# A change to a kernel

A Trainium2 kernel in raw Bass. Each change is traced through the code before it is run; then its result is given, and at the end why.

## The inputs

From the reference program:

~~~python
D_MODEL = 1024
BATCH = 1
SEQ = 512
DEPTH = 1
MIX_WIDTH = D_MODEL
ATT_WIDTH = MIX_WIDTH // 2
RWKV_WIDTH = MIX_WIDTH - ATT_WIDTH
HD_ATT = 64
H_ATT = ATT_WIDTH // HD_ATT
HD_RWKV = 64
H_RWKV = RWKV_WIDTH // HD_RWKV
Q_LORA = 256
KV_LATENT = 128
IDX_HEADS = 8
IDX_DIM = 64
TOPK_MAX = 256
Q_BLOCK = 128
NUM_BUCKETS = 32
MAX_DISTANCE = 128
DECAY_LORA = 64
AAA_LORA = 64
GATE_LORA = 160
GN_EPS = 64e-5
ATT_COLS = Q_LORA + KV_LATENT + IDX_DIM + IDX_HEADS
RWKV_COLS = 3 * RWKV_WIDTH + DECAY_LORA + AAA_LORA + GATE_LORA
IN_COLS = ATT_COLS + RWKV_COLS
D_FF = -(-8 * D_MODEL // 768) * 256
NORM_EPS = 1e-6
DEPTH_2 = 2
CHUNK = 64
RMS_EPS = 1e-6
D_FF_2 = 2816
POOL_WINDOWS = (2, 4, 8, 16)
POOL_GROUP = D_MODEL // 8
POOL_WIDTH = POOL_GROUP * len(POOL_WINDOWS)
FOX_HEADS = 8
FOX_HEAD_DIM = D_MODEL // (2 * FOX_HEADS)
FOX_WIDTH = FOX_HEADS * FOX_HEAD_DIM
AB_IN = POOL_WIDTH + 3 * FOX_WIDTH + FOX_HEADS
AB_MIX = POOL_WIDTH + FOX_WIDTH
MLA_HEADS = 16
MLA_V = 64
def setup_inputs(seed=0):
    out = dict(first_inputs(seed))
    for name, value in second_inputs(seed + 1).items():
        if name != "x":
            out[name + "_2"] = value
    return out
def setup_inputs(seed=0):
    import zlib
    import numpy as np
    out = dict(_drawn_inputs(seed))
    spreads = {}
    factors = {'mix_post_norm': 2.98,
     'ffn_post_norm': 3.696,
     'q_norm': 4.289,
     'kv_norm': 4.446,
     'idx_k_norm': 4.831,
     'w_decay_up': 8.0,
     'a0': 3.581,
     'k_k': 8.0,
     'k_a': 3.007,
     'ln_x_gain': 4.314,
     'ln_x_bias': 8.0,
     'mla_q_norm_2': 8.0,
     'mla_kv_norm_2': 8.0}
    for name, (base, spread) in spreads.items():
        noise = np.random.default_rng([zlib.crc32(name.encode()), seed]).standard_normal(out[name].shape)
        drawn = base * np.exp(spread * noise) if base else spread * noise
        out[name] = __import__('jax').numpy.asarray(drawn.astype(out[name].dtype))
    for name, factor in factors.items():
        out[name] = (out[name] * factor).astype(out[name].dtype)
    return out
~~~

## The kernel

This version passes the check below. Parts that the changes do not touch are left out, as marked.

~~~python
import math
from contextlib import ExitStack
import numpy as np
import concourse.bass as bass
from concourse import mybir
F32 = mybir.dt.float32
F32R = mybir.dt.float32r
I32 = mybir.dt.int32
ALU = mybir.AluOpType
ACT = mybir.ActivationFunctionType
AX = mybir.AxisListType
P = 128
T = 512
D = 1024
KD = D // P
F = 2816
KF = F // P
HD = 64
TB = T // P
# ... lines 20 to 46 left out
    at, out = base, {}
# ... lines 48 to 64 left out
    def add(self, name, count, src, marks=2, split=True):
# ... lines 66 to 83 left out
class Core:
    def __init__(self, nc, ctx, io, plan):
        self.nc, self.ctx, self.io, self.plan = nc, ctx, io, plan
        sb = lambda name, shape, dt=F32: ctx.enter_context(nc.sbuf_tensor(name, shape, dt))
# ... lines 88 to 96 left out
        self.bank = [ctx.enter_context(nc.psum_tensor(f"bank{i}", [P, 512], F32)) for i in range(8)]
# ... lines 98 to 102 left out
    def k(self, name):
        a, b = CONST[name]
        return self.const[:, a:b]
# ... lines 106 to 122 left out
class SumOfSquares:
    def __init__(self, K, st, tag, src, dst, bank):
        self.K, self.src, self.dst, self.bank = K, src, dst, bank
        self.s_sq, self.s_add, self.s_sum = st.sems(f"{tag}_squared", f"{tag}_added", f"{tag}_summed")
# ... lines 127 to 138 left out
        K, d = self.K, self.dst
# ... lines 140 to 147 left out
        K = self.K
        K.nc.scalar.activation(K.warm[:, :], K.k("eps")[:, 0:1], ACT.Sqrt)
class Rstd:
    def __init__(self, K, st, tag, bank, out, width, sums=None):
        self.K, self.bank, self.out, self.width, self.sums = K, bank, out, width, sums
        self.col = st.sb(f"{tag}_root", [P, TB])
        self.value = K.bank[out][:, :]
        self.s_root, self.s_inv, self.s_out = st.sems(f"{tag}_root", f"{tag}_inverse", f"{tag}_spread")
    def root(self, act):
        K = self.K
        if self.sums:
            act.wait_ge(self.sums.s_sum, 1)
        K.nc.scalar.activation(self.col[:, :], K.bank[self.bank][:, 0:TB], ACT.Sqrt, bias=K.k("eps")[:, 0:1],
                               scale=1.0 / self.width).then_inc(self.s_root, 1)
# ... lines 162 to 165 left out
        K = self.K
# ... lines 167 to 173 left out
class Split:
    PERIOD = 12
    def __init__(self, K, st, norm=None):
        self.K, self.nc, self.norm = K, K.nc, norm
        if norm:
            self.s_h, = st.sems("normed")
# ... lines 180 to 187 left out
        self.s_hh, self.s_hl, self.s_hl2 = st.sems("feat_high", "feat_low_even", "feat_low_odd")
    def high(self, act, name, r, t=0, words=SLOT):
        K, s = self.K, self.K.plan.segments[name]
# ... lines 191 to 196 left out
        self.nc.scalar.copy(self.wh[:, n % 2, 0:words], K.ring[:, n % RING, 0:words]).then_inc(K.high_done, 1)
    def low(self, dve, name, r, t=0, words=SLOT):
        K, s = self.K, self.K.plan.segments[name]
# ... lines 200 to 203 left out
    def chunk(self, pe, name, r, width, t=0):
        K, s = self.K, self.K.plan.segments[name]
# ... lines 206 to 225 left out
    def features_scalar(self, act):
        K = self.K
        if self.norm:
            for k in range(KD):
                act.wait_ge(self.s_h, k + 1)
                self.nc.scalar.copy(self.hh[:, k, :], K.h[:, k, :]).then_inc(self.s_hh, 1)
    def normed_vector(self, dve):
        K, v = self.K, self.nc.vector
        gain, shift = self.norm
        dve.wait_ge(self.rstd.s_out, 1)
        for k in range(KD):
            ins = v.scalar_tensor_tensor(K.h[:, k, :], K.x[:, k, :], gain(k), self.rstd.value, ALU.mult, ALU.mult)
            if shift:
                dve.drain()
                ins = v.tensor_scalar(K.h[:, k, :], K.h[:, k, :], shift(k), None, ALU.add)
            ins.then_inc(self.s_h, 1)
# ... lines 242 to 261 left out
    def feature(self, pe, k, wait, cols=slice(0, T)):
# ... lines 263 to 266 left out
    last, n = None, 0
# ... lines 268 to 275 left out
        last = pe.matmul(out, al, bh, start=False, stop=stop and cur is None)
# ... lines 277 to 279 left out
        last = pe.matmul(out, a, b, start=start and n == 0, stop=stop and n == len(pairs) - 1)
    return last
def stage(K, name):
    st = ExitStack()
# ... lines 284 to 293 left out
    st.sem = sem
    st.sb = lambda n, shape, dt=F32: st.enter_context(nc.sbuf_tensor(f"{name}_{n}", shape, dt))
    st.sems = lambda *ns: [sem(n) for n in ns]
    return st
def start_stage(K, xin_rows):
    nc, io = K.nc, K.io
    with stage(K, "start") as st:
        rows = st.sb("rows", [P, 2, P])
        xin = st.sb("xin", [P, TB, D])
        s_const, s_x, s_zero, s_turned, s_copied = st.sems("const", "x", "zero", "turned", "copied")
        s_rows, st.n_rows = st.sems("rows_a", "rows_b"), [0, 0]
# ... lines 305 to 313 left out
        with nc.Block() as block:
# ... lines 315 to 328 left out
            def _(dve):
                nc.vector.memset(rows[:, :, :], 0.0).then_inc(s_zero, 1)
# ... lines 331 to 337 left out
            def _(pe):
                pe.wait_ge(s_const, 16)
                pe.wait_ge(s_rows[0], 16 * st.n_rows[0])
                pe.transpose(K.bank[0][:, 0:N_A], rows[0:N_A, 0, :], K.k("ident")[0:N_A, 0:N_A]).then_inc(s_turned, 1)
                pe.wait_ge(s_rows[1], 16 * st.n_rows[1])
                pe.transpose(K.bank[1][:, 0:N_B], rows[0:N_B, 1, :], K.k("ident")[0:N_B, 0:N_B]).then_inc(s_turned, 1)
                pe.wait_ge(s_x, 16 * TB)
# ... lines 345 to 373 left out
class Modulation:
    def __init__(self, K, st, name, first):
        self.K, self.nc, self.name, self.first = K, K.nc, name, first
        self.seg = K.plan.segments[name]
        self.row = st.sb("row", [1, 2, WC])
        self.s_silu, self.s_row, self.s_turned = st.sems("silu_c", "row_out", "row_turned")
# ... lines 380 to 388 left out
        K = self.K
# ... lines 390 to 407 left out
        K = self.K
        self.nc.scalar.activation(K.coef[:, 0:8], K.par[:, COL["c"]:COL["c"] + 8], ACT.Silu).then_inc(self.s_silu, 1)
    def scalar(self, act):
        K = self.K
# ... lines 412 to 416 left out
        K, v, mod, coef = self.K, self.nc.vector, self.K.mod, self.K.coef
# ... lines 418 to 454 left out
        K.sum_bank = nxt.bank
def norm_stage(K, name, jobs, carry=False, loads=None):
    nc = K.nc
    with stage(K, name) as st:
        sq = st.sb("sq", [P, sum(len(job[0]) for job in jobs), T])
        s_w, = st.sems("written")
        sums, rstds, at = [], [], 0
        for j, (tiles, width, _) in enumerate(jobs):
# ... lines 463 to 466 left out
        with nc.Block() as block:
# ... lines 468 to 472 left out
            def _(act):
# ... lines 474 to 478 left out
                if carry:
                    for k in range(KD):
                        act.wait_ge(s_w, k + 1)
# ... lines 482 to 496 left out
            def _(dve):
# ... lines 498 to 501 left out
                for r, (tiles, _, write) in zip(rstds, jobs):
                    dve.wait_ge(r.s_out, 1)
                    for i in range(len(tiles)):
                        write(i, r.value, dve).then_inc(s_w, 1)
# ... lines 506 to 513 left out
    norm_stage(K, name, [(tiles_of(K.h), D, write)], carry=True)
# ... lines 515 to 526 left out
def ffn_stage(K, name, residual, norm):
# ... lines 528 to 530 left out
    with stage(K, name) as st:
        S = Split(K, st, norm)
        ah, al = st.sb("act_hi", [P, 8, T], F32R), st.sb("act_lo", [P, 8, T], F32R)
        g, a = st.sb("silu", [P, 2, T]), st.sb("act", [P, 2, T])
        s_silu, s_act, s_al, s_free = st.sems("silu", "act", "act_low", "out_read")
# ... lines 536 to 659 left out
def linear_stage(K, name, tiles, banks=8, scalar=lambda t: t % 2 == 1, extra=None, src=None, norm=None, carry=False):
# ... lines 661 to 663 left out
    with stage(K, name) as st:
        S = Split(K, st, norm)
        s_v, s_s = st.sems("vector_out", "scalar_out")
        nxt = SumOfSquares(K, st, "next", tiles_of(K.x), tiles_of(K.h), 7) if carry else None
        mine = [scalar(t) for t in range(len(tiles))]
        if "sems" in extra:
            extra["sems"](st)
# ... lines 671 to 677 left out
        with nc.Block() as block:
# ... lines 679 to 698 left out
            def evacuate(e, side, split):
                for n, (seg, j, words, members) in enumerate(chunks):
# ... lines 701 to 703 left out
                    for t in members:
                        if mine[t] == side:
                            e.wait_ge(K.tiles_done, plan.tile(seg, j, tiles[t][2]))
                            shape = tiles[t][5]
                            ins = tiles[t][6](K.bank[t % banks][0:shape[0], 0:shape[1]], "scalar" if side else "vector")
                            ins.then_inc(s_s if side else s_v, 1)
# ... lines 710 to 746 left out
def feature_pairs(c0, rows=P):
    return lambda S, pe, w, wait: (((w[0][:, k, c0:c0 + rows], w[1][:, k, c0:c0 + rows]), S.feature(pe, k, wait))
                                   for k in range(KD))
def token_pairs(b):
    return lambda S, pe, w, wait: ((S.feature(pe, k, wait, slice(b * P, (b + 1) * P)), (w[0][:, k, :], w[1][:, k, :]))
# ... lines 752 to 758 left out
    tiles = [(name, n // 2, n % 2, WC, feature_pairs((n % 2) * P), (P, T), evac(n), SLOT) for n in range(KD)]
    if residual:
        linear_stage(K, name, tiles, banks=7, scalar=lambda t: False, src=y, carry=True)
    else:
        linear_stage(K, name, tiles, src=y)
def finish_stage(K):
    nc = K.nc
    with stage(K, "finish") as st:
        out = st.sb("out", [P, TB, D])
        s_h, s_t, s_cv, s_ca, s_d = st.sems("normed", "turned", "copied_vector", "copied_scalar", "stored")
        R = Rstd(K, st, "norm", K.sum_bank, 7, D)
        with nc.Block() as block:
            @block.scalar
            def _(act):
                R.root(act)
                for half in range(2):
                    act.wait_ge(s_t, 4 * half + 4)
                    for t in (1, 3):
                        nc.scalar.copy(out[:, t, half * 512:half * 512 + 512], K.bank[2 * t + half][:, :]).then_inc(s_ca, 1)
# ... lines 778 to 798 left out
            def _(sp):
# ... lines 800 to 804 left out
                sp.wait_ge(s_d, 16 * 2 * TB)
def in_proj_stage(K, M, norm):
# ... lines 807 to 809 left out
    def shifted(t, rows, mu, dst):
        def go(bank, engine):
            nc.vector.wait_ge(box["part_done"], t - 2)
            return nc.vector.scalar_tensor_tensor(dst, bank, K.coef[0:rows, 40 + mu:41 + mu],
                                                  box["part"][0:rows, t % 2, 0:T], ALU.mult, ALU.add)
        return go
    tiles = [("in_q", 0, m, WC, feature_pairs(m * P), (P, T), copier(nc, M.cq[:, m, :]), SLOT) for m in range(2)]
# ... lines 817 to 821 left out
    for n, (seg, m, width, rows, dst) in enumerate((("in_lora", 0, WC, P, M.wa), ("in_lora", 1, WC, P, M.g), ("in_lora2", 0, 32, 32, M.g2))):
        tiles.append((seg, 0, m, width, feature_pairs(m * P, rows), (rows, T), shifted(15 + n, rows, 12 + n, dst[0:rows, :]), KD * width))
        mus.append(12 + n)
    def sems(st):
        box["wik"], box["wiw"] = st.sb("wik", [P, KD, 2 * IDX_D]), st.sb("wiw", [P, KD, 8])
        box["part"] = st.sb("part", [P, 2, T + 1])
        box["w"], box["side"], box["part_done"], box["zero"] = st.sems("side_in", "side", "part", "zero")
        box["evac"] = None
# ... lines 830 to 833 left out
    def tensor(pe):
        pe.wait_ge(box["w"], 48)
        product(pe, K.bank[6][:, :], [(box["wik"][:, k, :], K.h[:, k, :]) for k in range(KD)]).then_inc(box["side"], 1)
        for b in range(TB):
# ... lines 838 to 844 left out
    def helper(e, t, bank):
        seg, j, m, _, _, shape, _, _ = tiles[t]
        if mus[t] is None:
# ... lines 848 to 860 left out
    linear_stage(K, "inproj", tiles, banks=6, scalar=lambda t: False,
                 extra={"sems": sems, "box": box, "sync": sync, "tensor": tensor, "before": before, "helper": helper, "vector": vector}, norm=norm)
# ... lines 863 to 872 left out
def dsa_prep_stage(K, A, M):
    nc, io = K.nc, K.io
    with stage(K, "dsaprep") as st:
# ... lines 876 to 880 left out
        far = nc.dram_tensor("bias_by_distance", (8, 640), F32, kind="Internal").ap()
        s_rev, s_far, s_sh, s_pe, s_ev = st.sems("rev", "far", "sh", "pe", "ev")
# ... lines 883 to 885 left out
        idt = K.k("ident")
        put([(K.bank[0][0:8, :], rb[:, :], bucket[:, 0:512])], lambda: nc.scalar.copy(rev[:, 0:512], K.bank[0][0:8, :]))
        put([(K.bank[1][0:8, 0:128], rb[:, :], bucket[:, 512:640])],
            lambda: nc.scalar.activation(rev[:, 512:640], K.bank[1][0:8, 0:128], ACT.Copy, bias=-BIG, scale=0.0))
        n_rev = len(steps)
        put([(K.bank[2][:, n * P:(n + 1) * P], wuk[:, n * P:(n + 1) * P], None) for n in range(4)],
            lambda: nc.scalar.copy(wukt[:, :, :].rearrange("p a b -> p (a b)"), K.bank[2][:, :]))
        n_ukt = len(steps)
        put([(K.bank[3][:, b * P:(b + 1) * P], M.ckv[:, b * P:(b + 1) * P], None) for b in range(4)],
            lambda: nc.scalar.copy(A.ckvt[:, :, :].rearrange("p a b -> p (a b)"), K.bank[3][:, :]))
        for n in range(4):
            b = (4 + n) % 8
            put([(K.bank[b][:, :], wuq[:, k, n * P:(n + 1) * P], M.cq[:, k, :]) for k in range(2)],
                lambda n=n, b=b: nc.scalar.copy(q[:, n, :], K.bank[b][:, :]))
        n_q = len(steps)
        for n in range(4):
            put([(K.bank[n][:, :], wiq[:, k, n * P:(n + 1) * P], M.cq[:, k, :]) for k in range(2)],
                lambda n=n: nc.scalar.copy(A.iq[:, n, :], K.bank[n][:, :]))
        for h in range(8):
            r, b = slice((h % 2) * 64, (h % 2) * 64 + 64), (4 + h) % 8
            put([(K.bank[b][:, :], wukt[r, h // 2, :], q[r, h // 2, :])],
                lambda h=h, b=b: nc.scalar.mul(A.qa[:, h, :], K.bank[b][:, :], HD ** -0.5))
        n_flip = len(steps)
        for h in range(8):
            b = (4 + h) % 8
            put([(K.bank[b][:, :], K.k("flip"), shifted[:, h, :])],
                lambda h=h, b=b: nc.scalar.copy(A.bias[:, h, :], K.bank[b][:, :]))
        with nc.Block() as block:
            @block.sync
            def _(sp):
                sp.wait_ge(s_ev, n_rev)
# ... lines 917 to 920 left out
            def _(pe):
                pe.wait_ge(K.dsa_bias_in, 32)
                for n, (mms, _) in enumerate(steps):
# ... lines 924 to 928 left out
                    if need > 0:
                        pe.wait_ge(s_ev, need)
                    for m, (out, a, b) in enumerate(mms):
                        if b is None:
# ... lines 933 to 935 left out
                    last.then_inc(s_pe, 1)
            @block.scalar
            def _(act):
                for n, (_, evac) in enumerate(steps):
                    act.wait_ge(s_pe, n + 1)
                    evac().then_inc(s_ev, 1)
def topk_stage(K, A, M):
    nc = K.nc
    with stage(K, "topk") as st:
# ... lines 945 to 947 left out
        s_pe, s_relu, s_acc, s_done, s_mask = st.sems("dots", "relu", "acc", "scored", "masked")
        mod = Modulation(K, st, "mod3", 24)
        with nc.Block() as block:
# ... lines 951 to 954 left out
            def _(pe):
                for i in range(1, TB):
                    n = (i + 1) * P
                    for h in range(8):
                        m = (i - 1) * 8 + h
                        r = slice((h % 2) * 64, (h % 2) * 64 + 64)
                        if m >= 4:
                            pe.wait_ge(s_relu, m - 3)
                        pe.matmul(K.bank[m % 4][:, 0:n], A.iq[r, h // 2, i * P:(i + 1) * P], M.ik[r, 0:n],
                                  start=True, stop=True).then_inc(s_pe, 1)
                mod.tensor(pe)
            @block.scalar
            def _(act):
                for m in range(24):
                    n = (m // 8 + 2) * P
                    act.wait_ge(s_pe, m + 1)
# ... lines 971 to 975 left out
            def _(pool):
                for i in range(1, TB):
# ... lines 978 to 982 left out
            def _(dve):
                for m in range(24):
# ... lines 985 to 988 left out
                    if h == 0:
                        ins = nc.vector.tensor_scalar(acc, relu[:, m % 2, 0:n], w, None, ALU.mult)
                    else:
                        ins = nc.vector.scalar_tensor_tensor(acc, relu[:, m % 2, 0:n], w, acc, ALU.mult, ALU.add)
                    ins.then_inc(s_acc, 1)
                    if h == 7:
                        dve.drain()
                        dve.sem_inc(s_done, 1)
                    else:
                        dve.drain()
                for i in range(1, TB):
                    n = (i + 1) * P
                    buf = sc[:, i - 1, 0:n]
                    dve.wait_ge(s_mask, i)
                    for _ in range(TOPK // 8):
                        nc.vector.max(top[:, :], buf)
                        dve.drain()
                        nc.vector.match_replace(buf, top[:, :], buf, TAKEN)
# ... lines 1007 to 1013 stand in the diff
    shared = vw == 64
    with stage(K, name) as st:
        S = st.sb("S", [P, 6, T])
        pt = st.sb("pt", [P, 4, T])
        bm = st.sb("bm", [P, 4, T]) if prep else None
        stat = st.sb("stat", [P, 3, 4, 2])
        s_score, s_bm, s_biased, s_exp, s_norm, s_turned, s_pt, s_pv, s_out = st.sems(
            "scored", "bias_made", "biased", "exp", "normed", "turned", "probs_out", "pv", "out")
        lo = lambda h: (h % 2) * 64 if shared else 0
        width = lambda n: (items[n][1] + 1) * P
        with nc.Block() as block:
            @block.sync
            def _(sp):
                pass
            @block.tensor
            def _(pe):
                for j in range(NP + 3):
                    if j < NP:
                        if j >= 2:
# ... lines 1033 to 1039 stand in the diff
                            if m >= 2:
                                pe.wait_ge(s_pt, m - 1)
                            for s in range(items[m][1] + 1):
                                last = pe.transpose(K.bank[4 + m % 2][:, s * P:(s + 1) * P], S[:, m % 6, s * P:(s + 1) * P], K.k("ident"))
                            last.then_inc(s_turned, 1)
                    if j >= 3:
                        g = j - 3
                        pe.wait_ge(s_pt, 2 * g + 2)
                        if g >= 2 if shared else g >= 1:
                            pe.wait_ge(s_out, g - 1 if shared else 2 * g)
                        pair = (2 * g, 2 * g + 1)
                        blocks = items[2 * g][1] + 1
                        if shared:
                            for s in range(blocks):
                                for m in pair:
                                    h = items[m][0]
                                    last = pe.matmul(K.bank[6 + g % 2][lo(h):lo(h) + vw, 0:P], v(h, s), pt[:, m % 4, s * P:(s + 1) * P],
                                                     start=s == 0, stop=s == blocks - 1)
                            last.then_inc(s_pv, 1)
                        else:
                            for m in pair:
                                product(pe, K.bank[6 + m % 2][:, 0:P], [(v(items[m][0], s), pt[:, m % 4, s * P:(s + 1) * P])
                                                                        for s in range(blocks)]).then_inc(s_pv, 1)
            @block.gpsimd
            def _(pool):
                if prep:
                    for n, (h, i) in enumerate(items):
                        if n >= 4:
                            pool.wait_ge(s_biased, n // 2 - 1)
                        prep(pool, bm[:, n % 4, 0:width(n)], h, i).then_inc(s_bm, 1)
            @block.vector
            def _(dve):
                for j in range(NP + 1):
                    if j < NP:
                        at = stat[:, j % 3]
                        for n in (2 * j, 2 * j + 1):
                            h, i = items[n]
                            w = width(n)
                            dve.wait_ge(s_score, n + 1)
                            if prep:
# ... lines 1080 to 1082 left out
                            table = bm[:, n % 4, 0:w] if prep else bias(h, i)
# ... lines 1084 to 1087 left out
                    if j >= 1:
                        g = j - 1
                        at = stat[:, g % 3]
                        dve.wait_ge(s_exp, 2 * g + 2)
                        nc.vector.reciprocal(at[:, 3, :], at[:, 2, :])
                        dve.drain()
                        for m in (2 * g, 2 * g + 1):
                            w = width(m)
                            nc.vector.tensor_scalar(S[:, m % 6, 0:w], S[:, m % 6, 0:w], at[:, 3, m % 2:m % 2 + 1], None, ALU.mult).then_inc(s_norm, 1)
            @block.scalar
            def _(act):
                for j in range(NP + 3):
                    if j < NP:
                        act.wait_ge(s_biased, j + 1)
                        at = stat[:, j % 3]
                        for n in (2 * j, 2 * j + 1):
                            w = width(n)
                            nc.scalar.activation(S[:, n % 6, 0:w], S[:, n % 6, 0:w], ACT.Exp, bias=at[:, 1, n % 2:n % 2 + 1], scale=1.0,
                                                 accum_out=at[:, 2, n % 2:n % 2 + 1]).then_inc(s_exp, 1)
                    if 2 <= j <= NP + 1:
                        for m in (2 * j - 4, 2 * j - 3):
                            w = width(m)
# ... lines 1110 to 1112 left out
                            nc.scalar.copy(pt[:, m % 4, 0:w], K.bank[4 + m % 2][:, 0:w]).then_inc(s_pt, 1)
                    if j >= 3:
                        g = j - 3
                        h, i = items[2 * g]
                        if shared:
                            act.wait_ge(s_pv, g + 1)
                            nc.scalar.copy(dest(h, i), K.bank[6 + g % 2][:, 0:P]).then_inc(s_out, 1)
                        else:
                            for m in (2 * g, 2 * g + 1):
                                h, i = items[m]
                                act.wait_ge(s_pv, m + 1)
                                nc.scalar.copy(dest(h, i), K.bank[6 + m % 2][:, 0:P]).then_inc(s_out, 1)
def value_stage(K, A, y):
    nc = K.nc
    with stage(K, "value") as st:
        s_pe, = st.sems("pe")
        with nc.Block() as block:
            @block.tensor
            def _(pe):
                for h in range(8):
                    pe.matmul(K.bank[h // 2][(h % 2) * 64:(h % 2) * 64 + 64, :], A.wuv[:, h, :], A.o[:, h, :],
                              start=True, stop=True).then_inc(s_pe, 1)
            @block.vector
            def _(dve):
                for n in range(4):
                    dve.wait_ge(s_pe, 2 * n + 2)
# ... lines 1139 to 1141 left out
def mixer1(K, norm):
    nc = K.nc
    with ExitStack() as st:
        sb = lambda n, shape: st.enter_context(nc.sbuf_tensor(n, shape, F32))
# ... lines 1146 to 1153 left out
        with ExitStack() as as_:
# ... lines 1155 to 1157 left out
            A.iq, A.ckvt, A.bias = ab("iq", [P, 4, T]), ab("ckvt", [P, TB, P]), ab("bias", [P, 8, T])
# ... lines 1159 to 1166 left out
            def prep(pool, out, h, i):
                w = (i + 1) * P
                table = A.bias[:, h, 384 - i * P:384 - i * P + w]
                if i == 0:
                    return nc.gpsimd.tensor_copy(out, table)
                return nc.gpsimd.tensor_tensor(out, table, A.mask[:, i - 1, 0:w], ALU.add)
            attention_stage(K, "dsa", 8, P, lambda h, i: A.qa[:, h, i * P:(i + 1) * P], lambda h, w: M.ckv[:, 0:w],
                            lambda h, s: A.ckvt[:, s, :], P, lambda h, i: A.o[:, h, i * P:(i + 1) * P], prep=prep)
            value_stage(K, A, y)
        out_stage(K, "out1", lambda k: y[:, k, :], False)
def rwkv_prep_stage(K, M, R, p):
# ... lines 1178 to 1182 left out
    with stage(K, f"rprep{p}") as st:
        s_w, s_lora, s_dots, s_sig, s_kk, s_sq, s_norm, s_root, s_l, s_exp, s_bd, s_zero = st.sems(
            "w", "lora", "dots", "sigmoid", "kk", "square", "norm", "root", "logs", "exp", "scaled", "zero")
        mod = Modulation(K, st, f"mod2_{p}", 16 + 2 * p)
        with nc.Block() as block:
            @block.sync
            def _(sp):
                if p == 0:
                    sp.dma_start(R.wl[0:64, :], io["w_decay_up"][0]).then_inc(s_w, 16)
                    sp.dma_start(R.wl[64:128, :], io["w_aaa_up"][0]).then_inc(s_w, 16)
                K.stream(sp, K.plan.end(f"mod2_{p}") + RING)
            @block.tensor
            def _(pe):
                if p == 0:
                    pe.wait_ge(s_w, 32)
# ... lines 1198 to 1204 left out
            def _(act):
# ... lines 1206 to 1210 left out
                nc.scalar.activation(lw, K.bank[0][:, :], ACT.Sigmoid, bias=K.p("w0", p)).then_inc(s_sig, 1)
                act.wait_ge(s_dots, 2)
                nc.scalar.activation(a, K.bank[1][:, :], ACT.Sigmoid, bias=K.p("a0", p)).then_inc(s_sig, 1)
# ... lines 1214 to 1218 left out
                nc.scalar.activation(eA, eA, ACT.Exp).then_inc(s_exp, 1)
                nc.scalar.activation(eN, L, ACT.Exp, scale=-1.0).then_inc(s_exp, 1)
                nc.scalar.activation(eC, eC, ACT.Exp).then_inc(s_exp, 1)
                nc.scalar.activation(R.eP[:, :], L, ACT.Exp).then_inc(s_exp, 1)
                mod.scalar(act)
            @block.gpsimd
            def _(pool):
# ... lines 1226 to 1230 left out
                for hh in range(2):
                    q = slice(64 * hh, 64 * hh + 64)
                    nc.gpsimd.tensor_copy(R.bd[q, 5, :, q], chunks(v)[q])
                pool.wait_ge(s_bd, 1)
                pool.wait_ge(s_exp, 3)
                for hh in range(2):
                    q = slice(64 * hh, 64 * hh + 64)
# ... lines 1238 to 1240 left out
            def _(dve):
# ... lines 1242 to 1266 left out
                dve.wait_ge(s_exp, 1)
                for n, (x, e) in enumerate(((kk, eA), (a, eN), (k, eN))):
                    if n == 1:
                        dve.wait_ge(s_exp, 2)
# ... lines 1271 to 1273 left out
                dve.wait_ge(s_exp, 4)
                nc.vector.tensor_tensor(R.rt[:, :], r, R.eP[:, :], ALU.mult)
                mod.vector(dve)
def rwkv_chunk_stage(K, R, p, yout):
# ... lines 1278 to 1281 left out
    with stage(K, f"rchunk{p}") as st:
# ... lines 1283 to 1287 left out
                st.sb(f"{n}{g}", [P, 4, P]) for n in ("at", "akt", "nt", "t", "tt", "x", "rbk"))
            G.append(B)
        S = st.sb("state", [P, 2, P])
        s_pe, s_dve, s_act, s_sp, s_sv = st.sems("products", "vector_out", "scalar_out", "state_product", "state")
# ... lines 1292 to 1296 left out
        def group_steps(g):
# ... lines 1298 to 1329 left out
            for m, (n, dst) in enumerate(turns):
                extra.append((g, turn(n, b0 + 3), [("act", lambda dst=dst: a.copy(flat(dst), bank(3)))]))
            extra.append((g, full(lambda c: bd(BD_K, c), lambda c: bd(BD_A, c), b0 + 3),
                [("dve", lambda: v.tensor_tensor(B.akt[:, :, :], bank3(3), wide(K.k("strict")), ALU.mult))]))
            up = K.k("upto").unsqueeze(1).broadcast_to([P, 8, C])
# ... lines 1335 to 1337 left out
            extra.append((g, full(sl(B.akt), sl(B.vt), b0 + 3), [("act", lambda: a.copy(flat(B.akt), bank(3)))]))
            for s in LEVELS[1:]:
# ... lines 1340 to 1345 left out
                ev = [("dve", lambda: v.tensor_tensor(B.TT[:, :, :], bank3(2), B.TT[:, :, :], ALU.add))]
                if not last:
                    mms = full(sl(B.TT), sl(B.X), b0 + 1) + mms
                    ev = [("dve", lambda: v.tensor_tensor(B.T[:, :, :], bank3(1), B.T[:, :, :], ALU.add))] + ev
# ... lines 1350 to 1353 left out
            put(full(sl(B.TT), sl(B.at), b0), [("act", lambda: a.copy(flat(B.X), bank(0)))])
            put(full(sl(B.TT), sl(B.akt), b0 + 1), [("act", lambda: a.copy(flat(B.T), bank(1)))])
# ... lines 1356 to 1365 left out
            put(full(sl(B.bht), sl(takv), b0, P, 0, (sl(B.kht), sl(B.vt))),
                [("act", lambda: a.copy(R.Z[:, 4 * g:4 * g + 4, :].rearrange("p a b -> p (a b)"), bank(0)))])
            put(full(sl(takv), rb, b0 + 1, C, 0, (sl(B.vt), rk)),
                [("act", lambda: a.copy(sp4(R.Y), bank3(1)[:, :, 0:C]))])
            return out
        one, two = group_steps(0), group_steps(1)
        for x, z in zip(one, two):
# ... lines 1373 to 1376 left out
        with nc.Block() as block:
# ... lines 1378 to 1381 left out
            def _(pe):
                for n, (g, mms, _) in enumerate(steps):
# ... lines 1384 to 1389 left out
                    for out, l, r, start, stop in mms:
                        if r is None:
# ... lines 1392 to 1394 left out
                    last.then_inc(s_pe, 1)
# ... lines 1396 to 1404 left out
            def _(dve):
                for n, (g, _, evacs) in enumerate(steps):
                    if n_dve[n]:
                        dve.wait_ge(s_pe, n + 1)
# ... lines 1409 to 1423 left out
            def _(act):
                for n, (g, _, evacs) in enumerate(steps):
                    if n_act[n]:
                        act.wait_ge(s_pe, n + 1)
# ... lines 1428 to 1430 left out
def rwkv_finish_stage(K, M, y):
    nc, io = K.nc, K.io
    with stage(K, "rfin") as st:
# ... lines 1434 to 1437 left out
        s_w, s_mean, s_yc, s_sq, s_var, s_root, s_rk, s_bonus, s_done = st.sems(
            "w", "mean", "centred", "square", "var", "root", "rk", "bonus", "done")
        with nc.Block() as block:
            @block.sync
            def _(sp):
                sp.dma_start(wg[:, :], io["w_gate_up"][0, 0:P, :]).then_inc(s_w, 16)
                sp.dma_start(wg2[:, :], io["w_gate_up"][0, P:P + 32, :]).then_inc(s_w, 16)
            @block.tensor
            def _(pe):
                pe.wait_ge(s_w, 32)
# ... lines 1448 to 1459 left out
            def _(act):
                for p in range(4):
# ... lines 1462 to 1467 left out
                    nc.scalar.activation(rs[:, p % 2, :], K.bank[4 * (p % 2) + 3][:, :], ACT.Sqrt, bias=K.k("eps")[:, 1:2],
# ... lines 1469 to 1489 left out
def rwkv(K, M, y):
    nc = K.nc
    with ExitStack() as st:
        sb = lambda n, shape: st.enter_context(nc.sbuf_tensor(n, shape, F32))
        R = Bag()
# ... lines 1495 to 1506 left out
def ab_in_stage(K, B, norm):
    nc, io = K.nc, K.io
    tiles = []
# ... lines 1510 to 1513 left out
    for j in range(2):
        for b in range(TB):
# ... lines 1516 to 1518 left out
    def sems(st):
        box["w"], box["pe"] = st.sems("wf", "f")
    def sync(sp):
        sp.dma_start(wf[:, :, :], io["ab_w_in_2"][0].rearrange("(k p) n -> p k n", p=P)[:, :, AB_F:AB_F + 8]).then_inc(box["w"], 16)
    def tensor(pe):
        pe.wait_ge(box["w"], 16)
        product(pe, K.bank[7][0:8, :], [(wf[:, k, :], K.h[:, k, :]) for k in range(KD)]).then_inc(box["pe"], 1)
    def vector(dve):
        dve.wait_ge(box["pe"], 1)
        nc.vector.tensor_scalar(B.z[:, :], K.bank[7][0:8, :], K.p("ab_b_forget_2")[0:8, :], None, ALU.add)
    linear_stage(K, "abin", tiles, banks=7, extra={"sems": sems, "sync": sync, "tensor": tensor, "vector": vector}, norm=norm)
def fox_prep_stage(K, B, y):
    nc, io = K.nc, K.io
    with stage(K, "foxprep") as st:
        e, l, one = st.sb("e", [8, T]), st.sb("l", [8, T]), st.sb("one", [8, T])
        inv = st.sb("inv", [P, 4, T])
# ... lines 1535 to 1542 stand in the diff
                for g in range(4):
                    sp.dma_start(inv[:, g, :], io["window"][g].partition_broadcast(P)).then_inc(s_w, 16)
                sp.dma_start(wp[:, :, :], io["pool_w_2"][0].rearrange("g k n -> k g n")).then_inc(s_w, 16)
            @block.gpsimd
            def _(pool):
                nc.gpsimd.memset(B.u[:, :, 0:PAD], 0.0)
                nc.gpsimd.memset(acc[:, :, 0:PAD], 0.0)
                pool.drain()
                pool.wait_ge(s_w, 80)
                for g in range(4):
                    cur = B.u[:, g, :]
                    for n in range(g + 1):
                        d = 1 << n
                        nc.gpsimd.tensor_tensor(acc[:, n % 2, PAD:], cur[:, PAD:], cur[:, PAD - d:T + PAD - d], ALU.add)
                        pool.drain()
                        cur = acc[:, n % 2, :]
                    nc.gpsimd.tensor_tensor(dif[:, g, :], cur[:, PAD:], inv[:, g, :], ALU.mult)
                    pool.drain()
                    nc.gpsimd.tensor_tensor(dif[:, g, :], dif[:, g, :], B.u[:, g, PAD:], ALU.subtract).then_inc(s_pool, 1)
            @block.scalar
            def _(act):
                act.wait_ge(s_z, 1)
# ... lines 1565 to 1579 stand in the diff
                nc.vector.tensor_scalar(e[:, :], e[:, :], 1.0, None, ALU.add).then_inc(s_e1, 1)
# ... lines 1581 to 1603 stand in the diff
def mixer2(K, norm):
    nc = K.nc
# ... lines 1606 to 1627 stand in the diff
MH = 16
TWO_PI_HI = 6.28125
TWO_PI_MID = float(np.float32(int((2 * math.pi - 6.28125) * 2 ** 20) / 2 ** 20))
TWO_PI_LO = 2 * math.pi - TWO_PI_HI - TWO_PI_MID
ROUND = 12582912.0
def mla_in_stage(K, B, norm):
    nc, io = K.nc, K.io
    w_in = io["mla_w_in_2"][0].rearrange("(k p) n -> p k n", p=P)
    tiles = [("mla_q", 0, m, WC, feature_pairs(m * P), (P, T), copier(nc, B.cq[:, m, :]), SLOT) for m in range(2)]
    tiles.append(("mla_kv", 0, 0, P, feature_pairs(0), (P, T), copier(nc, B.ckv[:, :]), KD * P))
    box = {}
    R = slice(64, 96)
    def sems(st):
        box["w"], box["pe"], box["pos"], box["ang"], box["sin"], box["rope"] = st.sems("wr", "rope", "pos", "angle", "sin", "rotated")
        box["wr"] = st.sb("wr", [P, KD, 2 * ROPE])
        box["pos_i"] = st.sb("pos_i", [P, T], I32)
        box["ang_t"], box["turn"] = st.sb("ang", [P, T]), st.sb("turn", [P, T])
# ... lines 1645 to 1684 left out
    linear_stage(K, "mlain", tiles, banks=4, scalar=lambda t: True,
                 extra={"sems": sems, "sync": sync, "tensor": tensor, "scalar": scalar, "before": before, "vector": vector}, norm=norm)
# ... lines 1687 to 1692 left out
def mla_prep_stage(K, B):
    nc, io = K.nc, K.io
    R = slice(64, 96)
    swap = K.h
    with stage(K, "mlaprep") as st:
        wq, wkv = B.wq, B.wkv
        s_pe, s_v, s_s, s_swap, s_q, s_rot, s_cos = st.sems("pe", "vector_out", "scalar_out", "swapped", "q", "rotated", "cos_part")
# ... lines 1700 to 1704 left out
        for b in range(TB):
# ... lines 1706 to 1708 left out
        with nc.Block() as block:
# ... lines 1710 to 1722 left out
            def _(pe):
                pe.wait_ge(K.mla_weights_in, 48)
                for t, (rows, _, pairs, _, _) in enumerate(steps):
                    if t >= 8:
                        pe.wait_ge(s_s if t % 2 else s_v, (t - 8) // 2 + 1)
                    product(pe, K.bank[t % 8][0:rows, :], pairs).then_inc(s_pe, 1)
            wide = lambda ap: ap[R, :].unsqueeze(1).broadcast_to([ROPE, 4, T])
            turned = lambda g: (B.Q[R, 4 * g:4 * g + 4, :], swap[R, 4 * (g % 2):4 * (g % 2) + 4, :])
            def rotate(g):
                q, w = turned(g)
# ... lines 1733 to 1737 left out
            def evacuate(e, side):
                for t, (rows, _, _, dst, scale) in enumerate(steps):
                    if side == 0 and t >= 12 and t % 4 == 0 and t // 4 - 3 < 4:
                        rotate(t // 4 - 3)
                    if t % 2 == side:
                        e.wait_ge(s_pe, t + 1)
                        if isinstance(dst, tuple):
                            copier(nc, dst[0])(K.bank[t % 8][0:64, :], "scalar" if side else "vector")
                            dst, rows = dst[1], slice(64, P)
                        else:
                            rows = slice(0, rows)
                        copier(nc, dst, scale)(K.bank[t % 8][rows, :], "scalar" if side else "vector").then_inc(s_s if side else s_v, 1)
            @block.scalar
            def _(act):
                nc.scalar.copy(B.K[R, :, :], B.kr[R, :].unsqueeze(1).broadcast_to([ROPE, MH, T]))
# ... lines 1753 to 1757 left out
            def _(pool):
                for g in range(4):
                    pool.wait_ge(s_q, g + 1)
                    q, _ = turned(g)
                    nc.gpsimd.tensor_tensor(q, q, wide(B.cos), ALU.mult).then_inc(s_cos, 1)
def mixer3(K, norm):
    nc = K.nc
    with ExitStack() as st:
        sb = lambda n, shape: st.enter_context(nc.sbuf_tensor(n, shape, F32))
        B = Bag()
        B.cq, B.ckv, B.sin, B.cos, B.kr = sb("mcq", [P, 2, T]), sb("mckv", [P, T]), sb("msin", [P, T]), sb("mcos", [P, T]), sb("mkr", [P, T])
        mla_in_stage(K, B, norm)
        with ExitStack() as inner:
            isb = lambda n, shape: inner.enter_context(nc.sbuf_tensor(n, shape, F32))
            B.V = isb("mV", [P, TB, 1024])
# ... lines 1773 to 1775 left out
def mla_body(K, B):
    nc = K.nc
    with ExitStack() as st:
# ... lines 1779 to 1785 left out
        r = lambda h: slice((h % 2) * 64, (h % 2) * 64 + 64)
        attention_stage(K, "mla", MH, QK, lambda h, i: B.Q[:, h, i * P:(i + 1) * P], lambda h, w: B.K[:, h, 0:w],
                        lambda h, s: B.V[:, s, h * 64:(h + 1) * 64], 64, lambda h, i: y[:, h // 2, i * P:(i + 1) * P],
                        bias=lambda h, i: K.k("chunked")[:, 384 - i * P:384 - i * P + (i + 1) * P])
def build(nc, io):
    plan = Plan()
    def cols(w, a, width):
        v = w.rearrange("(k p) n -> p k n", p=P)
        return lambda c: v[:, :, a + width * c:a + width * (c + 1)]
# ... lines 1795 to 1824 left out
        K = Core(nc, ctx, io, plan)
# ... lines 1826 to 1850 left out
    same = (i // C) == (j // C)
# ... lines 1852 to 1901 left out
~~~

## The check

Each version is built for the chip and then run in the instruction-level simulator with its race detector on. The run must end, and the outputs must be finite and agree with the reference within bounds. A version can fail by a data race, a semaphore race, a deadlock, NaN or inf, wrong values, a read of memory that it has not written, or a refusal by the build. The simulator fills memory that was never written with NaN and refuses most reads of bytes that still belong to an earlier tile.

## Change 1, to the kernel above

~~~diff
--- before.py
+++ after.py
@@ -1007,7 +1007,7 @@
                         dve.drain()
                     nc.vector.tensor_scalar(A.mask[:, i - 1, 0:n], buf, TAKEN, -BIG, ALU.not_equal, ALU.mult)
                 mod.vector(dve)
-def attention_stage(K, name, H, rows, q, k, v, vw, dest, bias=None, prep=None):
+def attention_stage(K, name, H, rows, q, k, v, vw, dest, bias=None, prep=None, decay=None):
     nc = K.nc
     items = [(h + e, i) for h in range(0, H, 2) for i in range(TB) for e in range(2)]
     N, NP = len(items), len(items) // 2
@@ -1033,7 +1033,13 @@
                             pe.wait_ge(s_biased, j - 1)
                         for n in (2 * j, 2 * j + 1):
                             h, i = items[n]
-                            pe.matmul(K.bank[n % 4][:, 0:width(n)], q(h, i), k(h, width(n)), start=True, stop=True).then_inc(s_score, 1)
+                            ins = pe.matmul(K.bank[n % 4][:, 0:width(n)], q(h, i), k(h, width(n)), start=True, stop=decay is None)
+                            if decay is None:
+                                ins.then_inc(s_score, 1)
+                        for n in (2 * j, 2 * j + 1) if decay else ():
+                            h, i = items[n]
+                            a, b = decay(h, i, width(n))
+                            pe.matmul(K.bank[n % 4][:, 0:width(n)], a, b, start=False, stop=True).then_inc(s_score, 1)
                     if 2 <= j <= NP + 1:
                         for m in (2 * j - 4, 2 * j - 3):
                             pe.wait_ge(s_norm, m + 1)
@@ -1535,8 +1541,8 @@
         wp = st.sb("wp", [P, 4, P])
         acc = st.sb("acc", [P, 2, T + PAD])
         dif = st.sb("dif", [P, 4, T])
-        s_w, s_z, s_exp, s_e1, s_ln, s_F, s_pe, s_ev, s_dif, s_pool, s_pp = st.sems(
-            "w", "z", "exp", "e1", "ln", "F", "turned", "out", "dif", "pool", "pooled")
+        ff, pick = st.sb("ff", [40, T]), st.sb("pick", [40, 8])
+        s_w, s_z, s_exp, s_e1, s_ln, s_F, s_pool, s_pp = st.sems("w", "z", "exp", "e1", "ln", "F", "pool", "pooled")
         with nc.Block() as block:
             @block.sync
             def _(sp):
@@ -1565,15 +1571,16 @@
                 nc.scalar.activation(e[:, :], e[:, :], ACT.Exp).then_inc(s_exp, 1)
                 act.wait_ge(s_e1, 1)
                 nc.scalar.activation(l[:, :], e[:, :], ACT.Ln).then_inc(s_ln, 1)
-                act.wait_ge(s_pe, 1)
-                nc.scalar.copy(B.F[:, :], K.bank[0][:, 0:32])
-                for h in range(8):
-                    act.wait_ge(s_pe, 2 + h)
-                    nc.scalar.copy(B.nF[:, h, :], K.bank[1 + h % 2][:, :]).then_inc(s_ev, 1)
+                act.wait_ge(s_F, 1)
+                for h in range(0, 8, 2):
+                    nc.scalar.mul(B.fq[:, h, :], ff[:, :], pick[:, h:h + 1])
             @block.vector
             def _(dve):
                 nc.vector.tensor_scalar(e[:, :], B.z[:, :], -1.0, None, ALU.mult)
                 nc.vector.memset(one[:, :], 1.0)
+                nc.vector.memset(ff[:, :], 1.0)
+                nc.vector.memset(B.fk[:, :], 1.0)
+                nc.vector.tensor_tensor(pick[:, :], K.k("ident")[0:40, 0:8], K.k("ident")[0:40, 32:40], ALU.add)
                 dve.drain()
                 nc.vector.tensor_tensor(e[:, :], e[:, :], B.z[:, :], ALU.min).then_inc(s_z, 1)
                 dve.wait_ge(s_exp, 1)
@@ -1581,23 +1588,16 @@
                 dve.wait_ge(s_ln, 1)
                 nc.vector.scalar_tensor_tensor(l[:, :], B.z[:, :], 0.0, l[:, :], ALU.min, ALU.subtract)
                 dve.drain()
-                nc.vector.tensor_tensor_scan(B.z[:, :], one[:, :], l[:, :], 0.0, ALU.mult, ALU.add)
+                nc.vector.tensor_tensor_scan(ff[0:8, :], one[:, :], l[:, :], 0.0, ALU.mult, ALU.add).then_inc(s_F, 1)
                 dve.drain()
-                nc.vector.tensor_scalar(e[:, :], B.z[:, :], -1.0, None, ALU.mult).then_inc(s_F, 1)
+                nc.vector.tensor_scalar(B.fk[32:40, :], ff[0:8, :], -1.0, None, ALU.mult)
+                for h in range(1, 8, 2):
+                    nc.vector.tensor_scalar(B.fq[:, h, :], ff[:, :], pick[:, h:h + 1], None, ALU.mult)
                 for g in range(4):
                     dve.wait_ge(s_pp, g + 1)
                     nc.vector.tensor_scalar(y[:, g, :], K.bank[4 + g][:, :], K.p("pool_scale_2", g), None, ALU.mult)
             @block.tensor
             def _(pe):
-                pe.wait_ge(s_F, 1)
-                for b in range(TB):
-                    last = pe.transpose(K.bank[0][:, 8 * b:8 * b + 8], B.z[:, b * P:(b + 1) * P], K.k("ident")[0:8, 0:8])
-                last.then_inc(s_pe, 1)
-                for h in range(8):
-                    if h >= 2:
-                        pe.wait_ge(s_ev, h - 1)
-                    pe.matmul(K.bank[1 + h % 2][:, :], K.k("ident")[0:8, h:h + 1].broadcast_to([8, P]), e[:, :],
-                              start=True, stop=True).then_inc(s_pe, 1)
                 for g in range(4):
                     pe.wait_ge(s_pool, g + 1)
                     pe.matmul(K.bank[4 + g][:, :], wp[:, g, :], dif[:, g, :], start=True, stop=True).then_inc(s_pp, 1)
@@ -1606,22 +1606,19 @@
     with ExitStack() as st:
         sb = lambda n, shape: st.enter_context(nc.sbuf_tensor(n, shape, F32))
         B = Bag()
-        B.q, B.k, B.v, B.F = sb("fq", [P, 4, T]), sb("fk", [P, 4, T]), sb("fv", [P, TB, 512]), sb("fF", [P, 32])
-        B.nF = sb("fnF", [P, 8, T])
+        B.q, B.k, B.v = sb("fq", [P, 4, T]), sb("fk", [P, 4, T]), sb("fv", [P, TB, 512])
+        B.fq, B.fk = sb("fdecay_q", [40, 8, T]), sb("fdecay_k", [40, T])
         y = K.h
         with ExitStack() as inner:
             isb = lambda n, shape: inner.enter_context(nc.sbuf_tensor(n, shape, F32))
             B.u, B.wf, B.z = isb("fu", [P, 4, T + PAD]), isb("fwf", [P, KD, 8]), isb("fz", [8, T])
             ab_in_stage(K, B, norm)
             fox_prep_stage(K, B, y)
-        def prep(pool, out, h, i):
-            w = (i + 1) * P
-            nc.gpsimd.tensor_scalar(out, B.nF[:, h, 0:w], B.F[:, 8 * i + h:8 * i + h + 1], None, ALU.add)
-            pool.drain()
-            return nc.gpsimd.tensor_tensor(out[:, w - P:w], out[:, w - P:w], K.k("causal")[:, T - P:T], ALU.add)
         r = lambda h: slice((h % 2) * 64, (h % 2) * 64 + 64)
         attention_stage(K, "fox", 8, HD, lambda h, i: B.q[r(h), h // 2, i * P:(i + 1) * P], lambda h, w: B.k[r(h), h // 2, 0:w],
-                        lambda h, s: B.v[:, s, h * 64:(h + 1) * 64], 64, lambda h, i: y[:, 4 + h // 2, i * P:(i + 1) * P], prep=prep)
+                        lambda h, s: B.v[:, s, h * 64:(h + 1) * 64], 64, lambda h, i: y[:, 4 + h // 2, i * P:(i + 1) * P],
+                        bias=lambda h, i: K.k("causal")[:, 384 - i * P:384 - i * P + (i + 1) * P],
+                        decay=lambda h, i, w: (B.fq[:, h, i * P:(i + 1) * P], B.fk[:, 0:w]))
         out_stage(K, "ab_out", lambda k: y[:, k, :], True)
 ROPE = 32
 QK = 96
~~~

### Trace

1. The hunks in order.
- `attention_stage` gains `decay=None`.
- The score loop: the first matmul gets `stop=decay is None`. With decay, a second loop adds a matmul with `start=False, stop=True` into `K.bank[n % 4]`, and `s_score` is incremented there.
- `fox_prep_stage` allocates `ff` [40, 512] and `pick` [40, 8], and drops `s_pe`, `s_ev` and `s_dif`.
- ACT: the PSUM copies go. It waits on `s_F` and writes even heads of `B.fq`.
- DVE: memsets of `ff` and `B.fk`, then `pick`. The scan goes to `ff[0:8]`, and `B.fk[32:40]` and the odd heads of `B.fq` are written.
- PE: the transposes and broadcasts go.
- `mixer2`: `B.F` and `B.nF` become `B.fq` and `B.fk`; `prep` becomes `bias` plus `decay`.

2. The algebra. `pick` is `ident[0:40, 0:8] + ident[0:40, 32:40]`, so `pick[p,h]` is 1 at p = h and at p = 32+h. `ff` holds F in rows 0..7 and 1.0 in rows 8..39. For h = 0, `fq` has F_0(t) at row 0 and 1 at row 32; for h = 7, F_7(t) at row 7 and 1 at row 39; other rows are zero. `fk` has 1.0 in rows 0..31 and -F in rows 32..39. The contraction is F_h(t)·1 + 1·(-F_h(s)). The old table was `B.nF` (-F along keys) plus `B.F` (F at the query). The two are the same quantity.

3. Is it added at the right scale? The old table joined after the score left PSUM, while the new term is inside PSUM, so a scale on the evacuation would hurt. Lines 1084 to 1087 are left out. `attention_stage` takes no scale, though, and DSA scales its own query with `nc.scalar.mul(A.qa[:, h, :], ..., HD ** -0.5)` at rows = 128, so a scale derived from `rows` would spoil DSA. The printed lines place the scale upstream, which leaves the decay unscaled.

4. The mask. The old code added `K.k("causal")[:, 384:512]` to the last 128 columns only. The new slice for i = 0 is 384:512, for i = 1 256:512 and for i = 3 0:512; its last block is always 384:512. The earlier columns must be zero. The definition is left out, but that `T-P:T` is the diagonal block fits a sliding table whose earlier columns are all visible. The mla call slices "chunked" identically. Nothing printed contradicts this.

5. DVE order in `fox_prep_stage`. The memsets of `ff` and `B.fk` and the write of `pick` come before the first `dve.drain()`. The scan overwrites `ff[0:8]` long after that drain, so the memset cannot land later. After the scan there is another drain, and only then is `ff[0:8]` read for `B.fk[32:40]`. The memset of `B.fk` was also drained. The odd-head products read `ff` and `pick`, both drained. `B.fk[32:40]` and `B.fq` do not overlap. No read follows an unfinished write.

6. ACT's reads. `act.wait_ge(s_F, 1)` is met by one increment, attached to the scan itself, so `ff` rows 0..7 are complete. Rows 8..39 and `pick` were finished by the drain ahead of it. DVE writes neither tensor afterwards. ACT writes h = 0, 2, 4, 6 and DVE h = 1, 3, 5, 7, so all eight planes of 40 rows are written and none twice. The pair Exp, `s_e1`, Ln, `s_ln` is unchanged, and `B.z` now stays a read-only input.

7. Operand legality. `pick` has two SBUF inputs, both starting at partition 0. `fk[32:40]` from `ff[0:8]` has one input at 0 and an output at 32; both starts are quadrant starts. The pointer scalars are [40, 1] in the same quadrant start as `ff`. `nc.scalar.mul` with a [40, 1] operand is an ACTIVATE with a scale; the Trainium skill (ScalarE: Activation LUTs) says scale may be a per-partition pointer. The matmul takes [40, 128] stationary and [40, w] moving, w at most 512, in one bank.

8. PE score loop, j = 0: n = 0 (head 0, rows 0..63) goes to bank 0 and n = 1 (head 1, rows 64..127) to bank 1, then decay n = 0 and n = 1 with rows 0..39. Do the open groups disturb each other? Their banks differ, and the PSUM page's `first_mm` clears only its own bank, so `start=False` adds to the first product. At j = 2 banks 0 and 1 return with `pe.wait_ge(s_biased, 1)`, which covers pair 0. At j = 15, n = 30 and 31 use banks 2 and 3 with a wait for 14, covering pair 13 (n = 26, 27), their last users.

9. Counts. Each n gives one `s_score` increment in order: decay n, then decay n+1. DVE waits n+1, after both matmuls of that bank. With decay `None`, dsa and mla keep their increment. `s_biased` still comes from the vector side, and with no `prep` the pool body is empty, so no `s_bm` wait is left to a dead producer, provided the left-out `s_bm` wait stands under the printed `if prep:`.

10. Different row tiles into one bank: q for odd n uses rows 64..127 and its decay uses rows 0..39, both in bank n % 4. The PSUM page says such writes from different row tiles must not coincide. Could they? Between them stands decay n, which shares its row tile with decay n+1 and has the same width. The TensorE page says MATMULs start and end in program order, so decay n ends no earlier than q of n+1, and decay n+1 streams behind decay n through the same rows. The separated loops therefore keep the pair apart; had the decay followed its own q directly, they could overlap. A detector that demands a semaphore here is the remaining risk.

11. Removed waits. PE's `s_F` wait goes, while `s_F` is now raised by the scan for ACT; ACT's `s_pe` waits go with their increments. The pooled path keeps `s_pool` and `s_pp`, with banks 4..7. `s_w` 80 is five DMAs of 16. Unused names have no remaining printed user.

12. Space. Per partition, `F` 128 B and `nF` 16384 B go; `fq` 16384 B and `fk` 2048 B come: +1920 B. foxprep adds 2048 + 32 B. The attention stage loses `bm`, 8192 B. The total cannot be formed, and the growth is about 4 KiB in a stage with modest buffers. The new tensor names do not repeat "fq" or "fk".

13. Precision. Products by 1 and 0 in F32 are exact up to accumulation rounding; with F in the hundreds the error is near 1e-5, like the old add.

14. Weighing. No certain fault was found. The riskiest new access is the decay matmul for odd n in the same bank as a different row tile's product, closed by the intervening decay matmul on the same rows. Next come the left-out causal table and space. The forecast is a pass.

Verdict before the run: it passes the check (chance of passing: 80 in 100).

### Result

The version failed with a data race.

~~~text
PsumBankConflict: PSUM bank conflict (core 0): PE WRITE(bank1) and the earlier PE WRITE(bank1) both use PSUM bank 1, partitions 0-31, and nothing orders them: the earlier instruction is PE instruction #6074 and engine PE is only synchronized with PE instructions through #6072. PSUM collision: two Tensor Engine matmuls from different row tiles (stationary operands at SBUF partitions 64 and 0, tiling mode 64x128) write the same PSUM bank quadrant (partitions 0-127 and 0-127) without ordering. The PE array runs different row tiles of one tiling mode concurrently; on trn2 this is NRT error 1004 (PSUM_COLLISION) at 4 or more fp32 columns per matmul and silently wrong sums at 1-2 columns.
Prior Instruction I-11089 :  PE Matmult out=[dt.float32@bank1_set:[[512, 128], [1, 128]]] in=[dt.float32@fk_set+131072:[[2048, 64], [1, 128]], dt.float32@fq_set+131072:[[2048, 64], [1, 128]]] start_tensor_calc=True stop_tensor_calc=False tile_size=(64, 128) tile_position=(64, 0) 
Current Instruction I-11091 :  PE Matmult out=[dt.float32@bank1_set:[[512, 128], [1, 128]]] in=[dt.float32@fdecay_k_set:[[512, 40], [1, 128]], dt.float32@fdecay_q_set+512:[[4096, 40], [1, 128]]] start_tensor_calc=False stop_tensor_calc=True tile_size=(64, 128) tile_position=(0, 0)  update:S[fox_scored]++1
~~~

## Trying a fix

Step 10 names the pair: I-11089 (partition 64, #6074) is the score product for n = 1, I-11091 (partition 0) its decay product, both in bank 1. Its closing argument fails: PE is synchronized only through #6072. The repair tried here supplies a completion wait between them.

~~~diff
--- before.py
+++ after.py
@@ -1020,4 +1020,5 @@
         s_score, s_bm, s_biased, s_exp, s_norm, s_turned, s_pt, s_pv, s_out = st.sems(
             "scored", "bias_made", "biased", "exp", "normed", "turned", "probs_out", "pv", "out")
+        s_dot, = st.sems("dotted")
         lo = lambda h: (h % 2) * 64 if shared else 0
         width = lambda n: (items[n][1] + 1) * P
@@ -1035,9 +1036,10 @@
                             h, i = items[n]
                             ins = pe.matmul(K.bank[n % 4][:, 0:width(n)], q(h, i), k(h, width(n)), start=True, stop=decay is None)
-                            if decay is None:
-                                ins.then_inc(s_score, 1)
+                            ins.then_inc(s_score if decay is None else s_dot, 1)
                         for n in (2 * j, 2 * j + 1) if decay else ():
                             h, i = items[n]
                             a, b = decay(h, i, width(n))
+                            if n % 2:
+                                pe.wait_ge(s_dot, n + 1)
                             pe.matmul(K.bank[n % 4][:, 0:width(n)], a, b, start=False, stop=True).then_inc(s_score, 1)
                     if 2 <= j <= NP + 1:
~~~

The wait for n + 1 counts every score product through n, so odd n's product has completed before its decay. Even n stays in one row tile. The next pair's increments follow the wait, so no semaphore race or deadlock arises. `s_score` keeps its counts. The new cost is one semaphore per attention stage. The earlier columns of "causal" and the final values could still hide a second fault; a pass is likely. Chance of passing: 87 in 100.

The patched version passed the check.

The pass confirms that a completion wait on `s_dot` between the odd head's score product and its decay product is enough for the check; the patched version was not run on a chip. It cures the fault and keeps the whole change; the odd head's decay product, and what PE issues after it, now waits for the score product to complete. `s_dot` is also allocated, unused, where `decay` is `None`.

## Why change 1 failed

The rule is in the message and in the Trainium skill (PSUM — Partial Sum Buffer): different row tiles of one tiling mode may not write one bank and quadrant at once, and queue order alone does not separate them. Before the change each use of a bank had a single score matmul, and `pe.wait_ge(s_biased, j - 1)` stood before the bank's next use.

A chip may be exposed too: the skill page reports error 1004 at 4 or more columns, and these matmuls have at least 128. Whether this pair, with one matmul between, overlaps on a chip was not run.

The trace in hindsight. Step 10 went wrong. It found the exact pair but closed it with "decay n+1 streams behind decay n through the same rows", and left only a detector's demand as a risk. It took completion order on the PE queue, with one intervening matmul, as separation. The PSUM page leaves it to software to synchronize row tiles that share a bank; completing in program order does not by itself stop two streams from overlapping, and the check does not count a matmul between them as an order. The program order that the step quotes holds; the conclusion that it keeps the pair apart was not shown. The slices `(h % 2) * 64` against `B.fq[:, h, ...]` and the absence of any `wait_ge` between the two loops showed the fault.

Step 8 looked at `first_mm` clearing and at the reuse of banks between pairs, not at a collision inside a pair. Step 14 repeated the mistaken closure.

To carry over. When a second matmul writes a bank and quadrant that an earlier one writes, whether it accumulates or not, compare the start partitions of its operands with those of the first. Different row tiles of one tiling mode need a wait that covers the first one's completion, or an explicit drain, between them, and the check takes neither PE order nor an intervening matmul in its place.
